# A change to a kernel

A Trainium2 kernel in Tile for eight cores. Each change is traced through the code before it is run; then its result is given, and at the end why.

## The inputs

From the reference program:

~~~python
D_MODEL = 1024
BATCH = 1
SEQ = 256
DEPTH = 2
N_MEM = 256
N_MIXERS = 2
N_CONV_LAYERS = (DEPTH + 1) // 2
N_NSA_LAYERS = DEPTH // 2
CONV_WIDTH = 3
NSA_HEADS = 16
NSA_HEAD_DIM = D_MODEL // NSA_HEADS
NSA_KV_GROUPS = 4
NSA_HPG = NSA_HEADS // NSA_KV_GROUPS
CMP_BLOCK = 32
CMP_STRIDE = 16
CMP_HIDDEN = 2 * NSA_HEAD_DIM
SEL_BLOCK = 64
SEL_TOPK = 16
SEL_FORCE = 1.0e4
WINDOW = 512
Q_BLOCK = 128
XATTN_HEADS = 4
XATTN_HEAD_DIM = 128
XATTN_WIDTH = XATTN_HEADS * XATTN_HEAD_DIM
MIX_WIDTH = D_MODEL + XATTN_WIDTH
CONV_IN_WIDTH = 3 * D_MODEL + XATTN_WIDTH
NSA_IN_WIDTH = (NSA_HEADS * NSA_HEAD_DIM + 6 * NSA_KV_GROUPS * NSA_HEAD_DIM
                + 3 * NSA_HEADS + XATTN_WIDTH)
FFN_HIDDEN = ((8 * D_MODEL + 3 * 256 - 1) // (3 * 256)) * 256
REL_BUCKETS = 32
REL_MAX_DIST = 128
RMS_EPS = 1e-6
NEG = -1e30
kernel_name = "hybrid_shortconv_nsa_interleaved"
_drawn_inputs = setup_float32
def setup_float32(seed: int = 0) -> dict:
    key = jax.random.key(0)
    ks = jax.random.split(key, 24)
    nrm = lambda k, shape, fan_in: jax.random.normal(k, shape, jnp.float32) * (fan_in ** -0.5)
    gain = lambda k, shape: 1.0 + 0.1 * jax.random.normal(k, shape, jnp.float32)
    return {
        "x": jax.random.normal(ks[0], (BATCH, SEQ, D_MODEL), jnp.float32),
        "mem": jax.random.normal(ks[1], (BATCH, N_MEM, D_MODEL), jnp.float32),
        "norm_mix_g": gain(ks[2], (DEPTH, D_MODEL)),
        "norm_mem_g": gain(ks[3], (DEPTH, D_MODEL)),
        "norm_ffn_g": gain(ks[4], (DEPTH, D_MODEL)),
        "norm_final_g": gain(ks[5], (D_MODEL,)),
        "w_in_conv": nrm(ks[6], (N_CONV_LAYERS, D_MODEL, CONV_IN_WIDTH), D_MODEL),
        "conv_w": nrm(ks[7], (N_CONV_LAYERS, CONV_WIDTH, D_MODEL), CONV_WIDTH),
        "w_in_nsa": nrm(ks[8], (N_NSA_LAYERS, D_MODEL, NSA_IN_WIDTH), D_MODEL),
        "cmp_pos_k": 0.1 * jax.random.normal(ks[9], (N_NSA_LAYERS, CMP_BLOCK, NSA_HEAD_DIM), jnp.float32),
        "cmp_w1_k": nrm(ks[10], (N_NSA_LAYERS, CMP_BLOCK * NSA_HEAD_DIM, CMP_HIDDEN), CMP_BLOCK * NSA_HEAD_DIM),
        "cmp_w2_k": nrm(ks[11], (N_NSA_LAYERS, CMP_HIDDEN, NSA_HEAD_DIM), CMP_HIDDEN),
        "cmp_pos_v": 0.1 * jax.random.normal(ks[12], (N_NSA_LAYERS, CMP_BLOCK, NSA_HEAD_DIM), jnp.float32),
        "cmp_w1_v": nrm(ks[13], (N_NSA_LAYERS, CMP_BLOCK * NSA_HEAD_DIM, CMP_HIDDEN), CMP_BLOCK * NSA_HEAD_DIM),
        "cmp_w2_v": nrm(ks[14], (N_NSA_LAYERS, CMP_HIDDEN, NSA_HEAD_DIM), CMP_HIDDEN),
        "rel_bias": 0.5 * jax.random.normal(ks[15], (REL_BUCKETS, NSA_HEADS), jnp.float32),
        "w_mem_kv": nrm(ks[16], (DEPTH, D_MODEL, 2 * XATTN_WIDTH), D_MODEL),
        "w_out": nrm(ks[17], (DEPTH, MIX_WIDTH, D_MODEL), MIX_WIDTH),
        "w_ffn_in": nrm(ks[18], (DEPTH, D_MODEL, 2 * FFN_HIDDEN), D_MODEL),
        "w_ffn_out": nrm(ks[19], (DEPTH, FFN_HIDDEN, D_MODEL), FFN_HIDDEN),
    }
def setup_float32(seed=0):
    import zlib
    import numpy as np
    out = dict(_drawn_inputs(seed))
    spreads = {}
    factors = {'norm_mem_g': 5.544,
     'cmp_pos_k': 64.0,
     'cmp_pos_v': 3.762,
     'cmp_w1_k': 4.014,
     'cmp_w2_k': 3.787,
     'rel_bias': 2.959}
    for name, (base, spread) in spreads.items():
        noise = np.random.default_rng([zlib.crc32(name.encode()), seed]).standard_normal(out[name].shape)
        drawn = base * np.exp(spread * noise) if base else spread * noise
        out[name] = __import__('jax').numpy.asarray(drawn.astype(out[name].dtype))
    for name, factor in factors.items():
        out[name] = (out[name] * factor).astype(out[name].dtype)
    return out
def setup_inputs():
    return {k: jnp.asarray(v).astype(jnp.bfloat16) for k, v in setup_float32(0).items()}
~~~

## The kernel

This version passes the check below.

~~~python
import math
import numpy as np
from concourse import mybir, bass
A = mybir.AluOpType
AF = mybir.ActivationFunctionType
bf = mybir.dt.bfloat16
f32 = mybir.dt.float32
NEG = -1e30
EPS = 1e-6
def input_shard_spec():
    return {}
def _onehots():
    n = np.arange(512)
    nf = np.maximum(n, 1).astype(np.float32)
    large = 16 + (np.log(nf / np.float32(16)) / np.float32(math.log(8)) * np.float32(16)).astype(np.int32)
    bucket = np.where(n < 16, n, np.minimum(large, 31))
    fwd = np.zeros((33, 512), np.float32)
    rev = np.zeros((33, 512), np.float32)
    for i in range(512):
        d = i - 256
        fwd[bucket[d] if d >= 0 else 32, i] = 1.0
        d = 255 - i
        rev[bucket[d] if d >= 0 else 32, i] = 1.0
    return np.concatenate([fwd, rev], axis=1)
def kernel(tc, ins, outs):
    nc = tc.nc
    out = outs[0]
    G = [list(range(8))]
    import ml_dtypes
    oh_dram = nc.inline_tensor(_onehots().astype(ml_dtypes.bfloat16))
    ud = nc.dram_tensor("u_rep", [2, 128, 512], bf)
    with tc.sbuf_pool(name="sb", bufs=1) as P, tc.sbuf_pool(name="wk", bufs=2) as W2, \
            tc.psum_pool(name="ps", bufs=5) as PS, tc.psum_pool(name="pt", bufs=2) as PT, \
            tc.psum_pool(name="pw", bufs=1) as PW:
        sb = lambda shape, dt, name: P.tile(shape, dt, name=name)
        wk = lambda shape, dt, name: W2.tile(shape, dt, name=name)
        bank = lambda: PS.tile([128, 512], f32, name="p")
        tbank = lambda: PT.tile([128, 8, 128], bf, name="t")
        mm = nc.tensor.matmul
        V, S, PL, SP = nc.vector, nc.scalar, nc.gpsimd, nc.sync
        ex = []
        for l in range(4):
            for hf in range(2):
                rcv = sb([128, 8, 128], bf, f"rcv{l}{hf}")
                hT = sb([128, 8, 128], bf, f"hT{l}{hf}")
                ssr = sb([128, 8, 1], f32, f"ssr{l}{hf}")
                snd = sb([128, 8, 128], bf, f"snd{l}{hf}")
                hb = sb([128, 128], bf, f"hb{l}{hf}")
                ssb = sb([128, 1], f32, f"ssb{l}{hf}")
                ex.append((rcv, hT, ssr, snd, hb, ssb))
        with tc.collective(replica_groups=G, shared_outs=[t[:] for e in ex for t in e[:3]],
                           shared_ins=[t[:] for e in ex for t in e[3:]], sems=24) as cc:
            kp = lambda ap: ap.rearrange("(k p) c -> p k c", p=128)
            def load(name, ap, shape):
                t = sb(shape, bf, name)
                SP.dma_start(out=t[:], in_=ap)
                return t
            x_sb = sb([128, 2, 1024], bf, "x_sb")
            mem_sb = sb([128, 2, 1024], bf, "mem_sb")
            for t, nm in ((mem_sb, "mem"), (x_sb, "x")):
                for hf in range(2):
                    SP.dma_start(out=t[:, hf, :], in_=ins[nm][0, hf * 128:(hf + 1) * 128, :])
            pid = SP.partition_id()
            pidp = PL.partition_id()
            one_ = sb([128, 1], f32, "one_")
            V.memset(one_[:], 1.0)
            S.activation(one_[:], one_[:], AF.Exp)
            grp = pid // 2
            ident = sb([128, 128], bf, "ident")
            PL.memset(ident[:], 1.0)
            PL.affine_select(out=ident[:], in_=ident[:], compare_op=A.is_equal, fill=0.0, base=0,
                             pattern=[[-1, 128]], channel_multiplier=1)
            mhalf = sb([128, 4], f32, "mhalf")
            PL.memset(mhalf[:], -0.5)
            PL.memset(mhalf[:, 3:4], -1.0)
            fsc = sb([128, 2], f32, "fsc")
            PL.memset(fsc[:, 0:1], 4.0)
            PL.memset(fsc[:, 1:2], 2.0)
            nsc = sb([128, 3], f32, "nsc")
            PL.memset(nsc[:, 0:1], 1.0)
            PL.memset(nsc[:, 1:2], 64.0)
            PL.memset(nsc[:, 2:3], 4.0)
            ones = sb([128, 1], bf, "ones")
            PL.memset(ones[:], 1.0)
            identf = sb([128, 128], f32, "identf")
            PL.tensor_copy(identf[:], ident[:])
            grows = sb([64, 128], bf, "grows")
            V.memset(grows[:], 0.0)
            vp = sb([128, 258], f32, "vp")
            PL.memset(vp[:, 0:2], 0.0)
            S.dma_start(out=grows[0:8, :], in_=ins["norm_mix_g"][0].rearrange("(k p) -> k p", p=128))
            S.dma_start(out=grows[8:24, :], in_=ins["norm_mem_g"].rearrange("l (k p) -> (l k) p", p=128))
            oh = sb([33, 1024], bf, "oh")
            PL.dma_start(out=oh[:], in_=oh_dram[:])
            tab = sb([33, 2], bf, "tab")
            V.memset(tab[:], NEG)
            PL.dma_start(out=tab[0:32, :], in_=ins["rel_bias"][:, bass.ds(pidp * 2, 2)])
            PL.dma_start(out=grows[24:27, :], in_=ins["conv_w"][0, :, bass.ds(pidp * 128, 128)])
            PL.dma_start(out=grows[27:29, :], in_=ins["norm_ffn_g"][:, bass.ds(pidp * 128, 128)])
            PL.dma_start(out=grows[29:30, :], in_=ins["norm_mix_g"][1:2, bass.ds(pidp * 128, 128)])
            PL.dma_start(out=grows[30:31, :], in_=ins["norm_final_g"][bass.ds(pidp * 128, 128)].unsqueeze(0))
            PL.dma_start(out=grows[32:48, :], in_=ins["cmp_pos_k"][0].rearrange("(j a) d -> j (a d)", a=2))
            PL.dma_start(out=grows[48:64, :], in_=ins["cmp_pos_v"][0].rearrange("(j a) d -> j (a d)", a=2))
            def load_wkv(l):
                t = sb([128, 8, 192], bf, f"wkv{l}")
                wm = kp(ins["w_mem_kv"][l])
                SP.dma_start(out=t[:, :, 0:128], in_=wm[:, :, bass.ds(grp * 128, 128)])
                SP.dma_start(out=t[:, :, 128:192], in_=wm[:, :, bass.ds(pid * 64 + 512, 64)])
                return t
            def load_wo(l):
                wt_ = load(f"wot{l}", ins["w_out"][l, bass.ds(pid * 128, 128), :], [128, 1024])
                wm_ = load(f"wom{l}", ins["w_out"][l, bass.ds(pid * 64 + 1024, 64), :], [64, 1024])
                return wt_, wm_
            def load_wi(l, gu):
                wf = kp(ins["w_ffn_in"][l])
                SP.dma_start(out=wfi[l][:, :, gu * 352:gu * 352 + 352], in_=wf[:, :, bass.ds(pid * 352 + 2816 * gu, 352)])
            def load_wfo(l):
                SP.dma_start(out=wfo[l][:, 0:2, :], in_=ins["w_ffn_out"][l, bass.ds(pid * 352, 256), :].rearrange("(k p) c -> p k c", p=128))
                SP.dma_start(out=wfo[l][0:96, 2, :], in_=ins["w_ffn_out"][l, bass.ds(pid * 352 + 256, 96), :])
            wns = kp(ins["w_in_nsa"][0])
            def load_wn_kv(ids):
                for i in ids:
                    dst = {0: 128, 1: 192, 2: 256, 4: 320, 3: 512, 5: 576}[i]
                    SP.dma_start(out=wn[:, :, dst:dst + 64], in_=wns[:, :, bass.ds(grp * 64 + 1024 + i * 256, 64)])
            def load_w1(i):
                nm = "kv"[i]
                SP.dma_start(out=w1[:, i], in_=ins[f"cmp_w1_{nm}"][0].rearrange("(j p) c -> p j c", p=128))
                for a in range(2):
                    SP.dma_start(out=w2[:, i, a, :], in_=ins[f"cmp_w2_{nm}"][0])
            def gate(ap):
                tc.keep_in_program_order(PL.memset(ap, 0.0))
            wcv = kp(ins["w_in_conv"][0])
            wkv = [load_wkv(0), None]
            wq0 = load("wq0", wcv[:, :, bass.ds(grp * 128 + 3072, 128)], [128, 8, 128])
            wB = sb([128, 3, 8, 128], bf, "wB")
            for i in (1, 2, 0):
                SP.dma_start(out=wB[:, i], in_=wcv[:, :, bass.ds(pid * 128 + i * 1024, 128)])
            wo = [load_wo(0), None]
            xcol = load("xcol", ins["x"][0, :, bass.ds(pid * 128, 128)].rearrange("(k p) c -> p k c", p=128), [128, 2, 128])
            wfi = [sb([128, 8, 704], bf, f"wfi{l}") for l in range(2)]
            wfo = [sb([128, 3, 1024], bf, f"wfo{l}") for l in range(2)]
            wn = sb([128, 8, 646], bf, "wn")
            wgate = sb([128, 8, 48], bf, "wgate")
            w1 = sb([128, 2, 16, 128], bf, "w1")
            w2 = sb([128, 2, 2, 64], bf, "w2")
            load_wi(0, 0)
            def loads_1():
                gate(wfi[0][0:1, 0, 352:353])
                load_wi(0, 1)
            def loads_2():
                gate(wfo[0][0:1, 0, 0:1])
                load_wfo(0)
            def loads_3():
                gate(wn[0:1, 0, 0:1])
                SP.dma_start(out=wn[:, :, 0:128], in_=wns[:, :, bass.ds(pid * 128, 128)])
                load_wn_kv((0, 1))
            def loads_4():
                gate(wn[0:1, 0, 256:257])
                load_wn_kv((2, 4, 3, 5))
                SP.dma_start(out=wn[:, :, 384:512], in_=wns[:, :, bass.ds(grp * 128 + 2608, 128)])
                SP.dma_start(out=wgate[:], in_=wns[:, :, 2560:2608])
            def loads_5():
                gate(w1[0:1, 0, 0, 0:1])
                load_w1(0)
            def loads_6():
                gate(w1[0:1, 1, 0, 0:1])
                load_w1(1)
            def loads_7():
                t = sb([128, 8, 192], bf, "wkv1")
                gate(t[0:1, 0, 0:1])
                wm = kp(ins["w_mem_kv"][1])
                SP.dma_start(out=t[:, :, 0:128], in_=wm[:, :, bass.ds(grp * 128, 128)])
                SP.dma_start(out=t[:, :, 128:192], in_=wm[:, :, bass.ds(pid * 64 + 512, 64)])
                wkv[1] = t
            def loads_8():
                gate(wfi[1][0:1, 0, 0:1])
                wo[1] = load_wo(1)
                load_wi(1, 0)
                load_wi(1, 1)
                load_wfo(1)
            loads = {1: loads_1, 2: loads_2, 3: loads_3, 5: loads_4, 7: loads_5, 8: loads_6, 9: loads_7, 11: loads_8}
            def sumsq(src, dst, use_act):
                junk = wk([128, 1024], bf, "junk")
                if use_act:
                    S.activation(junk[:], src, AF.Square, accum_out=dst)
                else:
                    V.tensor_tensor_reduce(out=junk[:], in0=src, in1=src, scale=1.0, scalar=0.0,
                                           op0=A.mult, op1=A.add, accum_out=dst)
            def rms2(ss, r):
                V.tensor_scalar(ss[:], ss[:], 1.0 / 1024, EPS, op0=A.mult, op1=A.add)
                PL.tensor_tensor(r[:], ss[:], mhalf[:, 0:2], op=A.pow)
            wp = PW.tile([128, 512], f32, name="wp")
            def warm(n):
                for _ in range(n):
                    tc.keep_in_program_order(mm(wp[:], lhsT=ident[:], rhs=mem_sb[:, 0, 0:512], start=True, stop=True))
            tg = tbank()
            nc.tensor.transpose(tg[:, 0, 0:64], grows[:], ident[0:64, 0:64])
            gT = sb([128, 32], f32, "gT")
            V.tensor_copy(gT[:], tg[:, 0, 0:32])
            posT = sb([128, 32], bf, "posT")
            S.copy(posT[:], tg[:, 0, 32:64])
            BT = [sb([128, 256], bf, f"BT{h}") for h in range(2)]
            Bc = sb([128, 2, 2, 16], f32, "Bc")
            PL.memset(Bc[:], NEG)
            vmask = sb([128, 1], f32, "vmask")
            PL.memset(vmask[:], 1.0)
            PL.affine_select(out=vmask[:], in_=vmask[:], compare_op=A.is_ge, fill=0.0, base=-31,
                             pattern=[[0, 1]], channel_multiplier=1)
            rm = sb([128, 2], f32, "rm")
            rx = sb([128, 2], f32, "rx")
            ssm = sb([128, 2], f32, "ssm")
            ssx = sb([128, 2], f32, "ssx")
            memT = sb([128, 8, 256], bf, "memT")
            hn0 = [sb([128, 8, 128], bf, f"hn0{hf}") for hf in range(2)]
            for hf in range(2):
                t = tbank()
                for k in range(8):
                    nc.tensor.transpose(t[:, k, :], mem_sb[:, hf, k * 128:(k + 1) * 128], ident[:])
                V.tensor_copy(memT[:, :, hf * 128:(hf + 1) * 128], t[:])
                sumsq(mem_sb[:, hf, :], ssm[:, hf:hf + 1], True)
            rms2(ssm, rm)
            for hf in range(2):
                t = tbank()
                for k in range(8):
                    nc.tensor.transpose(t[:, k, :], x_sb[:, hf, k * 128:(k + 1) * 128], ident[:])
                V.tensor_tensor(hn0[hf][:], t[:], gT[:, 0:8].unsqueeze(2).to_broadcast([128, 8, 128]), op=A.mult)
                sumsq(x_sb[:, hf, :], ssx[:, hf:hf + 1], True)
            rms2(ssx, rx)
            def xattn_kv(l):
                for k in range(8):
                    V.tensor_scalar(wkv[l][:, k, :], wkv[l][:, k, :], gT[:, 8 + 8 * l + k:9 + 8 * l + k], None, op0=A.mult)
                kT = sb([128, 2, 256], bf, f"xkT{l}")
                vN = sb([128, 2, 64], bf, f"xvN{l}")
                kn = wk([128, 2, 2, 128], bf, "kn")
                p = bank()
                for m in range(2):
                    for k in range(8):
                        mm(p[:, m * 192:m * 192 + 192], lhsT=memT[:, k, m * 128:(m + 1) * 128],
                           rhs=wkv[l][:, k, :], start=k == 0, stop=k == 7)
                    S.activation(kn[:, 0, m, :], p[:, m * 192:m * 192 + 128], AF.Copy, scale=rm[:, m:m + 1])
                    V.scalar_tensor_tensor(kn[:, 1, m, :], in0=p[:, m * 192:m * 192 + 128], scalar=rm[:, m:m + 1],
                                           in1=kn[:, 0, m, :], op0=A.mult, op1=A.subtract)
                    S.activation(vN[:, m, :], p[:, m * 192 + 128:m * 192 + 192], AF.Copy, scale=rm[:, m:m + 1])
                t = tbank()
                for i in range(2):
                    for m in range(2):
                        nc.tensor.transpose(t[:, i * 2 + m, :], kn[:, i, m, :], ident[:])
                V.tensor_copy(kT[:].rearrange("p a b -> p (a b)"), t[:, 0:4, :].rearrange("p a b -> p (a b)"))
                return kT, vN
            SC = 128 ** -0.5
            def xattn(qT, kv, dst, psc, nsc):
                kT, vN = kv
                p = bank()
                mm(p[:, 0:256], lhsT=qT[0], rhs=kT[:, 0, :], start=True, stop=False)
                mm(p[:, 0:256], lhsT=qT[0], rhs=kT[:, 1, :], start=False, stop=False)
                mm(p[:, 0:256], lhsT=qT[1], rhs=kT[:, 0, :], start=False, stop=True)
                m = wk([128, 1], f32, "xm")
                V.reduce_max(m[:], p[:, 0:256], axis=mybir.AxisListType.X)
                V.tensor_scalar(m[:], m[:], nsc, None, op0=A.mult)
                pr = wk([128, 256], bf, "xp")
                sm = wk([128, 1], f32, "xsum")
                S.activation(pr[:], p[:, 0:256], AF.Exp, bias=m[:], scale=psc, accum_out=sm[:])
                V.reciprocal(sm[:], sm[:])
                V.tensor_scalar(pr[:], pr[:], sm[:], None, op0=A.mult)
                yield
                t = tbank()
                for i in range(2):
                    nc.tensor.transpose(t[:, i, :], pr[:, i * 128:(i + 1) * 128], ident[:])
                pT = wk([128, 2, 128], bf, "xpT")
                V.tensor_copy(pT[:], t[:, 0:2, :])
                for i in range(2):
                    mm(p[0:64, 256:384], lhsT=vN[:, i, :], rhs=pT[:, i, :], start=i == 0, stop=i == 1)
                S.copy(dst, p[0:64, 256:384])
            sem_i = [0]
            def bcast(dst, src, **kw):
                sem = cc.sems[sem_i[0]]
                sem_i[0] += 1
                n = cc.remote_dma_broadcast_einops(dst[:], src[:], remote_sem=sem, **kw)
                cc.wait_inc(sem, n, acquire=[dst[:]])
                if sem_i[0] in loads:
                    loads[sem_i[0]]()
            hres = sb([128, 256], f32, "hres")
            hresg = sb([128, 256], f32, "hresg")
            GC = (27, 29, 28, 30)
            def send(l, hf, p0, p1):
                snd = ex[l * 2 + hf][3]
                S.copy(snd[:, 0:4, :].rearrange("p a b -> p (a b)"), p0[:])
                V.tensor_copy(snd[:, 4:8, :].rearrange("p a b -> p (a b)"), p1[:])
                bcast(ex[l * 2 + hf][0], snd, rearrange="R p S f -> S p R f")
            def reduce(l, hf):
                rcv, hT, ssr, snd, hb, ssb = ex[l * 2 + hf]
                p = bank()
                for j in range(8):
                    mm(p[:, 0:128], lhsT=ident[:], rhs=rcv[:, j, :], start=j == 0, stop=j == 7)
                hr = hres[:, hf * 128:(hf + 1) * 128]
                hrg = hresg[:, hf * 128:(hf + 1) * 128]
                V.scalar_tensor_tensor(hb[:], in0=p[:, 0:128], scalar=gT[:, GC[l]:GC[l] + 1], in1=hrg, op0=A.mult, op1=A.add)
                bcast(hT, hb, repeat="R p f -> S p R f")
                V.tensor_tensor(hr, p[:, 0:128], hr, op=A.add)
                sq = wk([128, 128], bf, "sq")
                S.activation(sq[:], hr, AF.Square)
                mm(p[:, 128:129], lhsT=sq[:], rhs=ones[:], start=True, stop=True)
                V.tensor_scalar(ssb[:], p[:, 128:129], 1.0 / 1024, EPS / 8, op0=A.mult, op1=A.add)
                bcast(ssr, ssb, repeat="R p f -> S p R f")
                if l < 3:
                    PL.tensor_scalar(hrg, hr, gT[:, GC[l + 1]:GC[l + 1] + 1], None, op0=A.mult)
            def rstat(l, hf, sc, ex_col, n):
                u = wk([128, 1], f32, "u")
                V.reduce_sum(u[:], ex[l * 2 + hf][2][:].rearrange("p a b -> p (a b)"), axis=mybir.AxisListType.X)
                r = wk([128, 3], f32, "r3")
                if sc is None:
                    PL.tensor_tensor(r[:, 0:1], u[:], mhalf[:, 0:1], op=A.pow)
                else:
                    u3 = wk([128, 3], f32, "u3")
                    V.tensor_scalar(u3[:, 0:n], sc, u[:], None, op0=A.mult)
                    PL.tensor_tensor(r[:, 0:n], u3[:, 0:n], mhalf[:, ex_col:ex_col + n], op=A.pow)
                return r
            def mix_out(l, hf, tok, mo, wo):
                ps = [bank(), bank()]
                for j in range(8):
                    mm(ps[j // 4][:, (j % 4) * 128:(j % 4 + 1) * 128], lhsT=wo[0][:, j * 128:(j + 1) * 128],
                       rhs=tok, start=j % 4 == 0, stop=False)
                for j in range(8):
                    mm(ps[j // 4][:, (j % 4) * 128:(j % 4 + 1) * 128], lhsT=wo[1][:, j * 128:(j + 1) * 128],
                       rhs=mo, start=False, stop=j % 4 == 3)
                send(l, hf, ps[0], ps[1])
            def ffn(l, hf, lay):
                wi, wo = wfi[lay], wfo[lay]
                hT = ex[(l - 1) * 2 + hf][1]
                pg, pu = bank(), bank()
                for k in range(8):
                    mm(pg[:, 0:352], lhsT=hT[:, k, :], rhs=wi[:, k, 0:352], start=k == 0, stop=k == 7)
                rh = rstat(l - 1, hf, fsc[:], 2, 2)
                for k in range(8):
                    mm(pu[:, 0:352], lhsT=hT[:, k, :], rhs=wi[:, k, 352:704], start=k == 0, stop=k == 7)
                th = wk([128, 352], f32, "th")
                S.activation(th[:], pg[:, 0:352], AF.Tanh, scale=rh[:, 0:1])
                V.scalar_tensor_tensor(th[:], in0=th[:], scalar=1.0, in1=pg[:, 0:352], op0=A.add, op1=A.mult)
                a = wk([128, 352], bf, "a")
                V.scalar_tensor_tensor(a[:], in0=th[:], scalar=rh[:, 1:2], in1=pu[:, 0:352], op0=A.mult, op1=A.mult)
                yield
                t = tbank()
                for i, n in ((0, 128), (1, 128), (2, 96)):
                    nc.tensor.transpose(t[0:n, i, :], a[:, i * 128:i * 128 + n], ident[:])
                aT = wk([128, 3, 128], bf, "aT")
                V.tensor_copy(aT[:, 0:2, :], t[:, 0:2, :])
                S.copy(aT[0:96, 2, :], t[0:96, 2, :])
                ps = [bank(), bank()]
                for j in range(8):
                    for i, n in ((0, 128), (1, 128), (2, 96)):
                        mm(ps[j // 4][:, (j % 4) * 128:(j % 4 + 1) * 128], lhsT=wo[0:n, i, j * 128:(j + 1) * 128],
                           rhs=aT[0:n, i, :], start=i == 0, stop=i == 2)
                send(l, hf, ps[0], ps[1])
                yield
                reduce(l, hf)
                yield
            tokT = sb([128, 256], bf, "tokT")
            qT0 = sb([128, 2, 256], bf, "qT0")
            moT = [sb([64, 256], bf, f"moT{l}") for l in range(2)]
            cw = gT[:, 24:27]
            kvs = [None, None]
            def conv(hf):
                sl = slice(hf * 128, (hf + 1) * 128)
                vsl = slice(2 + hf * 128, 2 + (hf + 1) * 128)
                p = bank()
                for i, wi in enumerate((1, 2, 0)):
                    for k in range(8):
                        mm(p[:, i * 128:(i + 1) * 128], lhsT=wB[:, wi, k, :], rhs=hn0[hf][:, k, :], start=k == 0, stop=k == 7)
                cS = wk([128, 128], f32, "cS")
                bS = wk([128, 128], f32, "bS")
                V.tensor_tensor(cS[:], p[:, 0:128], R2[:, sl], op=A.mult)
                V.tensor_tensor(vp[:, vsl], p[:, 128:256], cS[:], op=A.mult)
                V.tensor_tensor(bS[:], p[:, 256:384], R1[:, sl], op=A.mult)
                cv = wk([128, 128], f32, "cv")
                V.tensor_scalar(cv[:], vp[:, hf * 128:hf * 128 + 128], cw[:, 0:1], None, op0=A.mult)
                V.scalar_tensor_tensor(cv[:], in0=vp[:, hf * 128 + 1:hf * 128 + 129], scalar=cw[:, 1:2], in1=cv[:], op0=A.mult, op1=A.add)
                V.scalar_tensor_tensor(cv[:], in0=vp[:, vsl], scalar=cw[:, 2:3], in1=cv[:], op0=A.mult, op1=A.add)
                V.tensor_tensor(tokT[:, sl], cv[:], bS[:], op=A.mult)
            def bias_tables():
                for h in range(2):
                    p = bank()
                    mm(p[:], lhsT=tab[:, h:h + 1].to_broadcast([33, 128]), rhs=oh[:, 512:1024], start=True, stop=True)
                    u = wk([128, 512], bf, "urep")
                    S.copy(u[:], p[:])
                    SP.dma_start(out=ud[h], in_=u[:])
                    src = ud[h].rearrange("a b -> (a b)")[127:127 + 128 * 511].rearrange("(a b) -> a b", b=511)[:, 0:256]
                    SP.dma_start(out=BT[h][:], in_=src)
                p = bank()
                for hf in range(2):
                    for c in range(7 if hf == 0 else 15):
                        o = 256 + hf * 128 - (16 * c + 31)
                        mm(p[:, hf * 32 + c * 2:hf * 32 + c * 2 + 2], lhsT=oh[:, o:o + 128], rhs=tab[:], start=True, stop=True)
                for hf in range(2):
                    n = 7 if hf == 0 else 15
                    V.tensor_copy(Bc[:, hf, :, 0:n], p[:, hf * 32:hf * 32 + 2 * n].rearrange("p (c h) -> p h c", h=2))
            warm(8)
            bias_tables()
            kvs[0] = xattn_kv(0)
            warm(4)
            psc = sb([128, 2], f32, "psc")
            nsc_ = sb([128, 2], f32, "nsc_")
            V.tensor_scalar(psc[:], rx[:], SC, None, op0=A.mult)
            V.tensor_scalar(nsc_[:], rx[:], -SC, None, op0=A.mult)
            R1 = sb([128, 256], f32, "R1")
            R2 = sb([128, 256], f32, "R2")
            p = bank()
            for hf in range(2):
                mm(p[:, hf * 128:(hf + 1) * 128], lhsT=rx[:, hf:hf + 1].to_broadcast([128, 128]), rhs=identf[:], start=True, stop=True)
            S.copy(R1[:], p[:, 0:256])
            S.activation(R2[:], p[:, 0:256], AF.Square)
            p = bank()
            for hf in range(2):
                sl = slice(hf * 128, (hf + 1) * 128)
                for k in range(8):
                    mm(p[:, sl], lhsT=wq0[:, k, :], rhs=hn0[hf][:, k, :], start=k == 0, stop=k == 7)
                S.copy(qT0[:, 0, sl], p[:, sl])
                V.tensor_tensor(qT0[:, 1, sl], p[:, sl], qT0[:, 0, sl], op=A.subtract)
            t = tbank()
            for hf in range(2):
                nc.tensor.transpose(t[:, hf, :], xcol[:, hf, :], ident[:])
            xcT = t[:, 0:2, :].rearrange("p a b -> p (a b)")
            S.copy(hres[:], xcT)
            PL.tensor_scalar(hresg[:], hres[:], gT[:, 27:28], None, op0=A.mult)
            hcon = sb([128, 5], f32, "hcon")
            def pos_const():
                p = bank()
                for i in range(2):
                    for j in range(16):
                        mm(p[:, i:i + 1], lhsT=w1[:, i, j, :], rhs=posT[:, i * 16 + j:i * 16 + j + 1], start=j == 0, stop=j == 15)
                V.tensor_copy(hcon[:, 0:2], p[:, 0:2])
                V.tensor_scalar(hcon[:, 2:4], p[:, 0:2], 0.5, None, op0=A.mult)
                ht = wk([128, 1], f32, "ht")
                S.activation(ht[:], hcon[:, 2:3], AF.Tanh)
                V.scalar_tensor_tensor(hcon[:, 4:5], in0=ht[:], scalar=1.0, in1=hcon[:, 0:1], op0=A.add, op1=A.mult)
            qT = sb([128, 256], bf, "nqT")
            xqT = sb([128, 2, 256], bf, "nxqT")
            kvD = sb([128, 2, 258], bf, "kvD")
            K4 = sb([128, 256], bf, "K4")
            K5 = sb([128, 256], bf, "K5")
            vN = sb([128, 2, 2, 64], bf, "vN")
            PL.memset(kvD[:], 0.0)
            hmk = sb([128, 16], bf, "hmk")
            PL.memset(hmk[:], 0.0)
            hmv = sb([128, 2, 32], bf, "hmv")
            PL.memset(hmv[:], 0.0)
            kcBD = [sb([128, 32], bf, f"kcBD{i}") for i in range(2)]
            Vc = [sb([64, 128], bf, f"Vc{i}") for i in range(2)]
            Pc = [sb([128, 2, 32], bf, f"Pc{i}") for i in range(2)]
            for i in range(2):
                PL.memset(kcBD[i][:], 0.0)
                PL.memset(Vc[i][:], 0.0)
                PL.memset(Pc[i][:], 0.0)
            tok1 = sb([128, 256], bf, "tok1")
            def nsa(hf):
                sl = slice(hf * 128, (hf + 1) * 128)
                hT = ex[2 + hf][1]
                p0, p1 = bank(), bank()
                for k in range(8):
                    mm(p0[:, 0:384], lhsT=hT[:, k, :], rhs=wn[:, k, 0:384], start=k == 0, stop=k == 7)
                r = rstat(1, hf, nsc[:], 0, 3)
                for k in range(8):
                    mm(p1[:, 0:262], lhsT=hT[:, k, :], rhs=wn[:, k, 384:646], start=k == 0, stop=k == 7)
                r1 = r[:, 0:1]
                nA = wk([128, 7, 128], bf, "nA")
                V.tensor_scalar(nA[:, 1:3, :].rearrange("p a (d c) -> p a d c", d=2),
                                p0[:, 128:256].rearrange("p (a c) -> p a c", a=2).unsqueeze(2).to_broadcast([128, 2, 2, 64]),
                                r1, None, op0=A.mult)
                S.activation(nA[:, 0, :], p0[:, 0:128], AF.Copy, scale=r[:, 1:2])
                S.activation(nA[:, 3, :], p0[:, 256:384], AF.Copy, scale=r1)
                V.tensor_scalar(nA[:, 4, 0:64], p0[:, 320:384], r1, None, op0=A.mult)
                V.tensor_scalar(nA[:, 4, 64:128], p0[:, 256:320], r1, None, op0=A.mult)
                S.activation(nA[:, 5, :], p1[:, 0:128], AF.Copy, scale=r1)
                V.scalar_tensor_tensor(nA[:, 6, :], in0=p1[:, 0:128], scalar=r1, in1=nA[:, 5, :], op0=A.mult, op1=A.subtract)
                V.tensor_scalar(vN[:, hf].rearrange("p a b -> p (a b)"), p1[:, 128:256], r1, None, op0=A.mult)
                gth = wk([128, 6], f32, "gth")
                S.activation(gth[:], p1[:, 256:262], AF.Tanh, scale=r[:, 2:3])
                V.tensor_scalar(gth[:], gth[:], 0.5, 0.5, op0=A.mult, op1=A.add)
                if hf == 0:
                    V.tensor_scalar(gth[:, 0:2], gth[:, 0:2], vmask[:], None, op0=A.mult)
                yield
                t = tbank()
                for i in (1, 2, 0, 3, 4, 5, 6):
                    nc.tensor.transpose(t[:, i, :], nA[:, i, :], ident[:])
                c0 = 1 + hf * 128
                V.tensor_copy(kvD[0:64, :, c0:c0 + 128], t[0:64, 1:3, :])
                S.copy(kvD[64:128, :, c0 - 1:c0 + 127], t[64:128, 1:3, :])
                V.tensor_copy(qT[:, sl], t[:, 0, :])
                S.copy(K4[:, sl], t[:, 3, :])
                V.tensor_copy(K5[:, sl], t[:, 4, :])
                S.copy(xqT[:, :, sl], t[:, 5:7, :])
                yield
                b0, nb = (0, 7) if hf == 0 else (7, 8)
                nk = 128 * (hf + 1)
                pS = [bank(), bank()]
                for h in range(2):
                    hp = slice(h * 64, h * 64 + 64)
                    ks, kw = (K4, K5) if h == 0 else (K5, K4)
                    mm(pS[h][:, 0:nk], lhsT=qT[hp, sl], rhs=ks[hp, 0:nk], start=True, stop=True)
                    mm(pS[h][:, 256:256 + nk], lhsT=qT[hp, sl], rhs=kw[hp, 0:nk], start=True, stop=True)
                p = bank()
                for i in range(2):
                    for j in range(16):
                        st = 1 + 16 * b0 + 2 * j
                        mm(p[:, i * 8:i * 8 + nb], lhsT=w1[:, i, j, :],
                           rhs=kvD[:, i, st:st + 16 * (nb - 1) + 1:16], start=j == 0, stop=j == 15)
                mx = wk([128, 6], f32, "mx")
                sm = wk([128, 6], f32, "sm")
                L = wk([128, 2, 2, 256], f32, "L")
                Lc = wk([128, 2, 16], f32, "Lc")
                Pr = wk([128, 2, 2, 256], bf, "Pr")
                Pcx = wk([128, 2, 16], f32, "Pcx")
                for h in range(2):
                    for b in range(2):
                        ci = 2 + b * 2 + h
                        V.tensor_tensor_reduce(out=L[:, h, b, 0:nk], in0=pS[h][:, b * 256:b * 256 + nk], in1=BT[h][:, 256 - nk:256],
                                               scale=1.0, scalar=-3e38, op0=A.add, op1=A.max, accum_out=mx[:, ci:ci + 1])
                V.tensor_scalar(mx[:, 2:6], mx[:, 2:6], -1.0, None, op0=A.mult)
                hth = wk([128, 2, 8], f32, "hth")
                hx = wk([128, 2, 8], f32, "hx")
                for i in range(2):
                    S.activation(hth[:, i, 0:nb], p[:, i * 8:i * 8 + nb], AF.Tanh, bias=hcon[:, 2 + i:3 + i], scale=0.5)
                    V.tensor_scalar(hx[:, i, 0:nb], p[:, i * 8:i * 8 + nb], hcon[:, i:i + 1], None, op0=A.add)
                for h in range(2):
                    for b in range(2):
                        ci = 2 + b * 2 + h
                        S.activation(Pr[:, h, b, 0:nk], L[:, h, b, 0:nk], AF.Exp, bias=mx[:, ci:ci + 1], scale=1.0, accum_out=sm[:, ci:ci + 1])
                V.scalar_tensor_tensor(hth[:, 0, 0:nb], in0=hth[:, 0, 0:nb], scalar=1.0, in1=hx[:, 0, 0:nb], op0=A.add, op1=A.mult)
                V.tensor_scalar(hmk[:, b0:b0 + nb], hth[:, 0, 0:nb], hcon[:, 4:5], None, op0=A.subtract)
                V.scalar_tensor_tensor(hmv[:, :, b0:b0 + nb], in0=hth[:, 1, 0:nb].unsqueeze(1).to_broadcast([128, 2, nb]), scalar=1.0,
                                       in1=hx[:, 1, 0:nb].unsqueeze(1).to_broadcast([128, 2, nb]), op0=A.add, op1=A.mult)
                yield
                mm(p[:, 64:80], lhsT=w2[:, 0].rearrange("p a b -> p (a b)"), rhs=hmk[:], start=True, stop=True)
                mm(p[0:64, 128:256], lhsT=hmv[:].rearrange("p a b -> p (a b)"), rhs=w2[:, 1].rearrange("p a b -> p (a b)"), start=True, stop=True)
                V.tensor_scalar(kcBD[hf][0:64, 0:16], p[0:64, 64:80], 0.5, None, op0=A.mult)
                V.tensor_scalar(kcBD[hf][64:128, 16:32], p[64:128, 64:80], 0.5, None, op0=A.mult)
                S.mul(Vc[hf][0:16, 0:64], p[0:16, 128:192], 0.5)
                S.mul(Vc[hf][32:48, 64:128], p[32:48, 192:256], 0.5)
                xa = xattn((xqT[:, 0, sl], xqT[:, 1, sl]), kvs[1], moT[1][:, sl], SC, -SC)
                next(xa)
                yield
                mm(p[:, 96:128], lhsT=qT[:, sl], rhs=kcBD[hf][:], start=True, stop=True)
                for h in range(2):
                    V.tensor_tensor_reduce(out=Lc[:, h, :], in0=p[:, 96 + h * 16:112 + h * 16], in1=Bc[:, hf, h, :],
                                           scale=1.0, scalar=-3e38, op0=A.add, op1=A.max, accum_out=mx[:, h:h + 1])
                V.tensor_scalar(mx[:, 0:2], mx[:, 0:2], -1.0, None, op0=A.mult)
                for h in range(2):
                    S.activation(Pcx[:, h, :], Lc[:, h, :], AF.Exp, bias=mx[:, h:h + 1], scale=1.0, accum_out=sm[:, h:h + 1])
                V.reciprocal(sm[:], sm[:])
                V.tensor_tensor(sm[:], sm[:], gth[:], op=A.mult)
                for h in range(2):
                    V.tensor_scalar(Pc[hf][:, h, 0:16], Pcx[:, h, :], sm[:, h:h + 1], None, op0=A.mult)
                    for b in range(2):
                        ci = 2 + b * 2 + h
                        V.tensor_scalar(Pr[:, h, b, 0:nk], Pr[:, h, b, 0:nk], sm[:, ci:ci + 1], None, op0=A.mult)
                for _ in xa:
                    pass
                yield
                tC = tbank()
                nc.tensor.transpose(tC[0:64, 0, :], Pc[hf][:].rearrange("p a b -> p (a b)"), ident[:])
                PcT = wk([64, 128], bf, "PcT")
                S.copy(PcT[:], tC[0:64, 0, :])
                tP = tbank()
                nb2 = hf + 1
                for h in range(2):
                    for b in range(2):
                        for i in range(nb2):
                            nc.tensor.transpose(tP[:, (h * 2 + b) * nb2 + i, :], Pr[:, h, b, i * 128:(i + 1) * 128], ident[:])
                PrT = wk([128, 8, 128], bf, "PrT")
                hn = 2 * nb2
                V.tensor_copy(PrT[:, 0:hn, :], tP[:, 0:hn, :])
                S.copy(PrT[:, hn:2 * hn, :], tP[:, hn:2 * hn, :])
                yield
                pO = bank()
                mm(pO[:, 0:128], lhsT=Vc[hf][:], rhs=PcT[:], start=True, stop=False)
                for h in range(2):
                    for b in range(2):
                        for i in range(nb2):
                            mm(pO[h * 64:h * 64 + 64, 0:128], lhsT=vN[:, i, b, :], rhs=PrT[:, (h * 2 + b) * nb2 + i, :],
                               start=False, stop=b == 1 and i == nb2 - 1)
                V.tensor_copy(tok1[:, sl], pO[:, 0:128])
                yield
                mix_out(2, hf, tok1[:, sl], moT[1][:, sl], wo[1])
                yield
                reduce(2, hf)
                yield
            def final(hf):
                r = rstat(3, hf, None, 0, 1)
                hT = ex[6 + hf][1]
                t = tbank()
                for k in range(8):
                    nc.tensor.transpose(t[:, k, :], hT[:, k, :], ident[:])
                o = wk([128, 1024], bf, "junk")
                tf = t[:].rearrange("p a b -> p (a b)")
                V.tensor_scalar(o[:, 0:512], tf[:, 0:512], r[:, 0:1], None, op0=A.mult)
                S.activation(o[:, 512:1024], tf[:, 512:1024], AF.Copy, scale=r[:, 0:1])
                SP.dma_start(out=out[0, hf * 128:(hf + 1) * 128, :], in_=o[:])
            def half(hf):
                sl = slice(hf * 128, (hf + 1) * 128)
                yield from xattn((qT0[:, 0, sl], qT0[:, 1, sl]), kvs[0], moT[0][:, sl], psc[:, hf:hf + 1], nsc_[:, hf:hf + 1])
                yield
                conv(hf)
                yield
                mix_out(0, hf, tokT[:, sl], moT[0][:, sl], wo[0])
                yield
                reduce(0, hf)
                yield
                yield from ffn(1, hf, 0)
                yield from nsa(hf)
                yield from ffn(3, hf, 1)
                final(hf)
                yield
            gens = [half(0), half(1)]
            def run(s):
                for ch in s:
                    if next(gens[0 if ch == "A" else 1], 0) is None:
                        warm(3)
            run("ABABABABAB")
            run("AB")
            PL.tensor_copy(wn[:, :, 640:646].rearrange("p k (b h) -> p k b h", h=2),
                           wgate[:].rearrange("p k (b h) -> p k b h", h=16)[:, :, :, bass.ds(pidp * 2, 2)])
            run("ABAB")
            run("A")
            pos_const()
            kvs[1] = xattn_kv(1)
            run("B" + "AB" * 20)
~~~

## The check

Each version is built for the chip and then run in the instruction-level simulator with its race detector on. The run must end, and the outputs must be finite and agree with the reference within bounds. A version can fail by a data race, a semaphore race, a deadlock, NaN or inf, wrong values, a read of memory that it has not written, or a refusal by the build. The simulator fills memory that was never written with NaN and refuses most reads of bytes that still belong to an earlier tile. Tile gives a tile its slot at its first write; tiles of one tag take their slots in the order in which the code first writes them, while other ready work may be reordered; a deadlock over slots is found when the kernel is built.

## Change 1, to the kernel above

~~~diff
--- before.py
+++ after.py
@@ -62,6 +62,20 @@
                     SP.dma_start(out=t[:, hf, :], in_=ins[nm][0, hf * 128:(hf + 1) * 128, :])
             pid = SP.partition_id()
             pidp = PL.partition_id()
+            grows0 = sb([24, 128], bf, "grows0")
+            grows = sb([64, 128], bf, "grows")
+            V.memset(grows[:], 0.0)
+            oh = sb([33, 1024], bf, "oh")
+            tab = sb([33, 2], bf, "tab")
+            V.memset(tab[:], NEG)
+            PL.dma_start(out=grows[24:27, :], in_=ins["conv_w"][0, :, bass.ds(pidp * 128, 128)])
+            PL.dma_start(out=grows[27:29, :], in_=ins["norm_ffn_g"][:, bass.ds(pidp * 128, 128)])
+            PL.dma_start(out=grows[29:30, :], in_=ins["norm_mix_g"][1:2, bass.ds(pidp * 128, 128)])
+            PL.dma_start(out=grows[30:31, :], in_=ins["norm_final_g"][bass.ds(pidp * 128, 128)].unsqueeze(0))
+            PL.dma_start(out=tab[0:32, :], in_=ins["rel_bias"][:, bass.ds(pidp * 2, 2)])
+            PL.dma_start(out=oh[:], in_=oh_dram[:])
+            PL.dma_start(out=grows[32:48, :], in_=ins["cmp_pos_k"][0].rearrange("(j a) d -> j (a d)", a=2))
+            PL.dma_start(out=grows[48:64, :], in_=ins["cmp_pos_v"][0].rearrange("(j a) d -> j (a d)", a=2))
             one_ = sb([128, 1], f32, "one_")
             V.memset(one_[:], 1.0)
             S.activation(one_[:], one_[:], AF.Exp)
@@ -84,23 +98,10 @@
             PL.memset(ones[:], 1.0)
             identf = sb([128, 128], f32, "identf")
             PL.tensor_copy(identf[:], ident[:])
-            grows = sb([64, 128], bf, "grows")
-            V.memset(grows[:], 0.0)
             vp = sb([128, 258], f32, "vp")
             PL.memset(vp[:, 0:2], 0.0)
-            S.dma_start(out=grows[0:8, :], in_=ins["norm_mix_g"][0].rearrange("(k p) -> k p", p=128))
-            S.dma_start(out=grows[8:24, :], in_=ins["norm_mem_g"].rearrange("l (k p) -> (l k) p", p=128))
-            oh = sb([33, 1024], bf, "oh")
-            PL.dma_start(out=oh[:], in_=oh_dram[:])
-            tab = sb([33, 2], bf, "tab")
-            V.memset(tab[:], NEG)
-            PL.dma_start(out=tab[0:32, :], in_=ins["rel_bias"][:, bass.ds(pidp * 2, 2)])
-            PL.dma_start(out=grows[24:27, :], in_=ins["conv_w"][0, :, bass.ds(pidp * 128, 128)])
-            PL.dma_start(out=grows[27:29, :], in_=ins["norm_ffn_g"][:, bass.ds(pidp * 128, 128)])
-            PL.dma_start(out=grows[29:30, :], in_=ins["norm_mix_g"][1:2, bass.ds(pidp * 128, 128)])
-            PL.dma_start(out=grows[30:31, :], in_=ins["norm_final_g"][bass.ds(pidp * 128, 128)].unsqueeze(0))
-            PL.dma_start(out=grows[32:48, :], in_=ins["cmp_pos_k"][0].rearrange("(j a) d -> j (a d)", a=2))
-            PL.dma_start(out=grows[48:64, :], in_=ins["cmp_pos_v"][0].rearrange("(j a) d -> j (a d)", a=2))
+            S.dma_start(out=grows0[0:8, :], in_=ins["norm_mix_g"][0].rearrange("(k p) -> k p", p=128))
+            S.dma_start(out=grows0[8:24, :], in_=ins["norm_mem_g"].rearrange("l (k p) -> (l k) p", p=128))
             def load_wkv(l):
                 t = sb([128, 8, 192], bf, f"wkv{l}")
                 wm = kp(ins["w_mem_kv"][l])
@@ -194,11 +195,16 @@
                 for _ in range(n):
                     tc.keep_in_program_order(mm(wp[:], lhsT=ident[:], rhs=mem_sb[:, 0, 0:512], start=True, stop=True))
             tg = tbank()
-            nc.tensor.transpose(tg[:, 0, 0:64], grows[:], ident[0:64, 0:64])
+            nc.tensor.transpose(tg[:, 0, 0:24], grows0[:], ident[0:24, 0:24])
             gT = sb([128, 32], f32, "gT")
-            V.tensor_copy(gT[:], tg[:, 0, 0:32])
+            gT1 = sb([128, 8], f32, "gT1")
+            V.tensor_copy(gT[:, 0:24], tg[:, 0, 0:24])
             posT = sb([128, 32], bf, "posT")
-            S.copy(posT[:], tg[:, 0, 32:64])
+            def gains_late():
+                tg = tbank()
+                nc.tensor.transpose(tg[:, 0, 0:64], grows[:], ident[0:64, 0:64])
+                V.tensor_copy(gT1[:], tg[:, 0, 24:32])
+                S.copy(posT[:], tg[:, 0, 32:64])
             BT = [sb([128, 256], bf, f"BT{h}") for h in range(2)]
             Bc = sb([128, 2, 2, 16], f32, "Bc")
             PL.memset(Bc[:], NEG)
@@ -281,7 +287,7 @@
                     loads[sem_i[0]]()
             hres = sb([128, 256], f32, "hres")
             hresg = sb([128, 256], f32, "hresg")
-            GC = (27, 29, 28, 30)
+            GC = (3, 5, 4, 6)
             def send(l, hf, p0, p1):
                 snd = ex[l * 2 + hf][3]
                 S.copy(snd[:, 0:4, :].rearrange("p a b -> p (a b)"), p0[:])
@@ -294,7 +300,7 @@
                     mm(p[:, 0:128], lhsT=ident[:], rhs=rcv[:, j, :], start=j == 0, stop=j == 7)
                 hr = hres[:, hf * 128:(hf + 1) * 128]
                 hrg = hresg[:, hf * 128:(hf + 1) * 128]
-                V.scalar_tensor_tensor(hb[:], in0=p[:, 0:128], scalar=gT[:, GC[l]:GC[l] + 1], in1=hrg, op0=A.mult, op1=A.add)
+                V.scalar_tensor_tensor(hb[:], in0=p[:, 0:128], scalar=gT1[:, GC[l]:GC[l] + 1], in1=hrg, op0=A.mult, op1=A.add)
                 bcast(hT, hb, repeat="R p f -> S p R f")
                 V.tensor_tensor(hr, p[:, 0:128], hr, op=A.add)
                 sq = wk([128, 128], bf, "sq")
@@ -303,7 +309,7 @@
                 V.tensor_scalar(ssb[:], p[:, 128:129], 1.0 / 1024, EPS / 8, op0=A.mult, op1=A.add)
                 bcast(ssr, ssb, repeat="R p f -> S p R f")
                 if l < 3:
-                    PL.tensor_scalar(hrg, hr, gT[:, GC[l + 1]:GC[l + 1] + 1], None, op0=A.mult)
+                    PL.tensor_scalar(hrg, hr, gT1[:, GC[l + 1]:GC[l + 1] + 1], None, op0=A.mult)
             def rstat(l, hf, sc, ex_col, n):
                 u = wk([128, 1], f32, "u")
                 V.reduce_sum(u[:], ex[l * 2 + hf][2][:].rearrange("p a b -> p (a b)"), axis=mybir.AxisListType.X)
@@ -357,7 +363,7 @@
             tokT = sb([128, 256], bf, "tokT")
             qT0 = sb([128, 2, 256], bf, "qT0")
             moT = [sb([64, 256], bf, f"moT{l}") for l in range(2)]
-            cw = gT[:, 24:27]
+            cw = gT1[:, 0:3]
             kvs = [None, None]
             def conv(hf):
                 sl = slice(hf * 128, (hf + 1) * 128)
@@ -393,10 +399,9 @@
                 for hf in range(2):
                     n = 7 if hf == 0 else 15
                     V.tensor_copy(Bc[:, hf, :, 0:n], p[:, hf * 32:hf * 32 + 2 * n].rearrange("p (c h) -> p h c", h=2))
-            warm(8)
-            bias_tables()
+            warm(7)
             kvs[0] = xattn_kv(0)
-            warm(4)
+            gains_late()
             psc = sb([128, 2], f32, "psc")
             nsc_ = sb([128, 2], f32, "nsc_")
             V.tensor_scalar(psc[:], rx[:], SC, None, op0=A.mult)
@@ -420,7 +425,8 @@
                 nc.tensor.transpose(t[:, hf, :], xcol[:, hf, :], ident[:])
             xcT = t[:, 0:2, :].rearrange("p a b -> p (a b)")
             S.copy(hres[:], xcT)
-            PL.tensor_scalar(hresg[:], hres[:], gT[:, 27:28], None, op0=A.mult)
+            PL.tensor_scalar(hresg[:], hres[:], gT1[:, 3:4], None, op0=A.mult)
+            bias_tables()
             hcon = sb([128, 5], f32, "hcon")
             def pos_const():
                 p = bank()
@@ -612,14 +618,14 @@
             gens = [half(0), half(1)]
             def run(s):
                 for ch in s:
-                    if next(gens[0 if ch == "A" else 1], 0) is None:
-                        warm(3)
+                    next(gens[0 if ch == "A" else 1], 0)
             run("ABABABABAB")
             run("AB")
             PL.tensor_copy(wn[:, :, 640:646].rearrange("p k (b h) -> p k b h", h=2),
                            wgate[:].rearrange("p k (b h) -> p k b h", h=16)[:, :, :, bass.ds(pidp * 2, 2)])
             run("ABAB")
-            run("A")
+            run("ABA")
             pos_const()
+            run("BAB")
             kvs[1] = xattn_kv(1)
-            run("B" + "AB" * 20)
+            run("AB" * 20)
~~~

### Trace

1. The diff, in order.
 - Hunk 1 adds `grows0` [24,128] bf16 and moves `grows`, `oh`, `tab` with their memsets and eight GpSimd DMAs ahead of the constants.
 - Hunk 2 drops the old copies and sends the two ScalarE-queue loads to `grows0[0:8]` and `grows0[8:24]`.
 - Hunk 3 splits the gains transpose: `grows0` gives `gT[:, 0:24]`; `gains_late` gives `gT1` [128,8] f32 and `posT`, through tag "t".
 - Hunks 4 to 7 renumber `GC` and `cw` onto `gT1`.
 - Hunks 8 and 9 call `warm(7)`, drop `warm(4)`, call `gains_late` after `xattn_kv(0)`, and move `bias_tables` below the `hresg` write (tags "p", "urep").
 - Hunk 10 drops `warm(3)` from `run`, and moves `pos_const` and `xattn_kv(1)` later among the generator steps.

2. Are the moved names bound before use? `pidp` is bound on the line just above, `oh_dram` at the top, and `PL`, `V`, `sb` in the pool block. `gains_late` reads `grows`, `gT1`, `posT`, `ident`, all bound before its call. `cw = gT1[:, 0:3]` stands after `gT1` is created. No name is missing.

3. Who writes each byte of `grows0`? `norm_mix_g[0]` holds 1024 values, 8 rows of 128, filling rows 0 to 7. `norm_mem_g` holds 2×1024 values, 16 rows, filling rows 8 to 23. All 24 rows are covered without a memset. In `grows`, rows 0 to 23 and 31 keep the memset zero; 24–26, 27–28, 29, 30, 32–47 and 48–63 come from DMAs. The two memsets go on VectorE and the DMAs on GpSimd, so memset before DMA is an order that Tile's access history supplies for the same tile. No row reaches a transpose unwritten.

4. Is the 24-row transpose legal? Input [24,128], identity `ident[0:24, 0:24]`, output `tg[:, 0, 0:24]` bf16: both operands start at partition 0. The Trainium skill's PSUM page says a 2-byte transpose writes two slots at a time as one word; 24 is even, at unit step and a 4-byte start, so each element lands at its own address. `V.tensor_copy(gT[:, 0:24], tg[:, 0, 0:24])` reads just those columns. The late transpose writes 64 columns and reads 24:32 and 32:64, with no unwritten column. VectorE and ScalarE both read that one bank, and Tile orders same-bank pairs of engines.

5. Does any reader still want `gT` columns 24 to 31, now never written? Readers: `gT[:, 0:8]` in `hn0`; `gT[:, 8 + 8 * l + k:9 + 8 * l + k]`, whose last trip is l=1, k=7, column 23. `reduce`, `hresg` and `cw` now read `gT1`. Nothing passes column 23.

6. Does the renumbering hold? `gT1` column i is `grows` row 24+i. Old 27, 29, 28, 30 become 3, 5, 4, 6, which is the new `GC`. `cw` 24:27 becomes 0:3, and the first `hresg` uses 3:4, matching GC[0]. Each gain stays the same vector.

7. Are `gT1` and `posT` written before first read? `gains_late()` runs right after `xattn_kv(0)`; the first `gT1` read is the `hresg` line, further down, then `conv`. `posT` is read only in `pos_const`. `xattn_kv(0)` runs before `gains_late` but reads only `gT[:, 8:16]`. All reads follow their writes, so Tile records true dependences.

8. Does `bias_tables` still come before its readers? `BT` and `Bc` are read in `nsa` stages 3 and 5, inside `run`; the call precedes `gens`. The `PL.memset(Bc[:], NEG)` precedes it too, so the copies to columns 0:7 and 0:15 land over NEG. Its third "p" tile is written at columns 0:14 and 32:62 and read at exactly those. The `ud` write and read are DMAs on one queue, which the skill's DMA page says does not order them; the ordering must be Tile's tracked dependence of `in_=src` on `out=ud[h]`. Those two lines keep their relative order and addresses (127 + 128·511 = 65535, inside 65536), and nothing else touches `ud`, so the move adds no access pair.

9. Generator counts. One `half` reaches its yields as: 1–2 xattn, 3 conv, 4 mix_out, 5 reduce, 6–8 ffn, 9 nsa projections, 10 transposes, 11 scores and compression, 12 `kvs[1]` use, 13 to 17 rest of nsa, 18–20 ffn, 21 final. After the first runs A and B are at 6, then 8 after "ABAB". "ABA" makes A9, B9, A10; `pos_const` follows. "BAB" makes B10, A11, B11; `xattn_kv(1)` follows; then A12. Outside `pos_const`, `hcon` is first read in A11, after `pos_const`. `kvs[1]` is first evaluated in A12, when it is no longer None. The late placement stays on the safe side by one step.

10. Are the weights there? Broadcast counts: A4→1, B4→2, A5→3,4, B5→5,6, A7→7, B7→8, A8→9,10, B8→11,12. `w1` and `w2` come at 7 and 8, `wkv[1]` at 9, `wo[1]` at 11; all precede A9. `wgate` comes at 5, in B5, before the `wn` copy after step 6. The last trips reach 24 for 24 semaphores, unchanged. Each receive buffer and semaphore is used once, so removing the `warm(3)` matmuls cannot expose a reuse.

11. Can the new order exhaust "p" (5 slots)? A11 writes pS, pS, pA; B11 pS, pS, pB. The sixth waits for a pS of A, released by VectorE reductions that need only `BT` and that pS. `xattn_kv(1)` then takes one while pA and pB are held until step 13; its readers need nothing later. A12 and B12 take one each: pA, pB, xaA, xaB is four, beside at most one transient. Tag "t" during `xattn_kv(1)`: B10's tile is freed by its copies, which were issued earlier. `gains_late` takes one "t" after the `xattn_kv(0)` one, also freed by copies. No wait points forward.

12. Tags from the two-slot pool: `gth` (9 to 13), `mx`, `sm`, `Pr` (11 to 14) keep two live, A and B; `kn`, `urep`, `ht` are short-lived. The interleaving of A and B letters is the same as before, so no third holder appears.

13. Space. Permanent tiles rounded to 32 bytes: exchanges 51712, then weights, constants and activations bring 166720; `grows0` 256 and `gT1` 32 make 167008. Two-slot tiles sum to 20704, doubled 41408. Total 208416 against about 208 KiB (about 212,800), a margin of about 4,400 bytes. PSUM stays 5+2+1 = 8 banks.

14. `warm(7)` still writes `wp`, which nobody reads; its operands `ident` and `mem_sb` are written earlier. `next(gen, 0)` advances exactly as before.

15. Weighing: no fault remains. The riskiest new access is the first `gT1` read in the `hresg` line, closed by `gains_late()` standing above it; next is `hcon` in A11, closed by `pos_const()` between "ABA" and "BAB". The forecast is a pass, with the residual doubt in the scheduler's slot handling.

Verdict before the run: it passes the check (chance of passing: 88 in 100).

### Result

The version passed the check.

## Why change 1 passed

A near version read memory that it had not written, or went out of bounds:

~~~text
concourse.bass_interp.WorkerFailure: Worker process crashed during simulation: 1 (exit code 1), 2 (exit code 1), 3 (exit code 1), 4 (exit code 1), 5 (exit code 1), 6 (exit code 1), 7 (exit code 1), 8 (exit code 1)
Worker 1 raised RuntimeError: Attempt to read data for sbuf tensor hcon_437 (id: 115) accessed memory that's uninitialized
(The other workers' errors are in this exception's `raised`, and on stderr.)
~~~

From that version to this one:

~~~diff
--- before.py
+++ after.py
@@ -625,7 +625,7 @@
                            wgate[:].rearrange("p k (b h) -> p k b h", h=16)[:, :, :, bass.ds(pidp * 2, 2)])
             run("ABAB")
-            run("ABABA")
+            run("ABA")
             pos_const()
-            run("B")
+            run("BAB")
             kvs[1] = xattn_kv(1)
             run("AB" * 20)
~~~

The easiest place to break was `hcon`. Only `pos_const` writes it. Outside `pos_const`, its first readers stand in the third stage of `nsa`: `bias=hcon[:, 2 + i:3 + i]` and `hcon[:, i:i + 1]`. A half reaches that stage on its eleventh `next`.

After "ABABABABAB", "AB" and "ABAB" each half has taken eight steps. `run("ABA")` makes A9, B9, A10; then `pos_const()` runs; then `run("BAB")` makes B10, A11, B11. So the write is traced before A11 reads. `kvs[1]` is set next, just ahead of A12, which uses it.

The near version has `run("ABABA")` before `pos_const()`, so A11 is traced first. Its run stops with "sbuf tensor hcon_437 ... accessed memory that's uninitialized". The message names the buffer but not the instruction; likely it is the `Tanh` bias read or the `hx` add of A11.

The deciding rule is Tile's, and the message agrees with it: Tile derives dependences from the order in which accesses are traced, so a read traced ahead of the only write has no writer to wait for.

The other moved bytes hold as well: `gains_late()` stands above the first `gT1` read, and all 24 rows of `grows0` are loaded.

The trace in hindsight. Step 9 decided it: it counted the yields, placed A11 after `pos_const()` and A12 after `xattn_kv(1)`, and the near version's message confirms the first of these two boundaries; it does not test the second. Recounted: 8 × 6464 = 51712 exchange bytes, 167008 permanent, 41408 in the two-slot pool, 208416 in all with about 4,400 to spare; 24 broadcasts for 24 semaphores; columns of `gT` read up to 23. The pass settles at the build the doubt over slots in tag "p", and in the simulator the order of the `ud` write and read, which step 8 rested on Tile's tracking of DRAM accesses; on a chip, not run.

To carry over. When a call that writes a shared constant moves among hand-interleaved generator steps, count each generator's yields and confirm that the call is traced before the first step that reads that constant.
